# A change to a kernel

A Trainium2 kernel in raw Bass. Each change is traced through the code before it is run; then its result is given, and at the end why.

## The inputs

From the reference program:

~~~python
D_MODEL = 1024
BATCH = 1
SEQ = 2048
DEPTH = 1
CHUNK = 64
RMS_EPS = 1e-6
GDN_HEADS = 8
GDN_DK = 128
GDN_DV = 128
GDN_CONV = 4
SWA_HEADS = 16
SWA_KV_HEADS = 2
SWA_HEAD_DIM = 64
SWA_WINDOW = 128
SWA_BAND_CHUNKS = SWA_WINDOW // CHUNK
REL_BUCKETS = 32
REL_MAX_DIST = 128
GDN_QK_W = GDN_HEADS * GDN_DK
GDN_V_W = GDN_HEADS * GDN_DV
GDN_CONV_CH = 2 * GDN_QK_W + GDN_V_W
SWA_Q_W = SWA_HEADS * SWA_HEAD_DIM
SWA_KV_W = SWA_KV_HEADS * SWA_HEAD_DIM
IN_SPLITS = (GDN_QK_W, GDN_QK_W, GDN_V_W, GDN_HEADS, GDN_HEADS, GDN_V_W,
             SWA_Q_W, SWA_KV_W, SWA_KV_W, SWA_Q_W, D_MODEL, D_MODEL)
D_IN = sum(IN_SPLITS)
SPLIT_POINTS = tuple(int(v) for v in np.cumsum(IN_SPLITS)[:-1])
kernel_name = "hybrid_gdn_swa_sink_gated_merge"
_drawn_inputs = setup_inputs
def setup_inputs(seed: int = 0) -> dict:
    key = jax.random.key(seed)
    ks = jax.random.split(key, 14)
    f32 = jnp.float32
    nrm = jax.random.normal
    x = nrm(ks[0], (BATCH, SEQ, D_MODEL), f32)
    norm_w = 1.0 + 0.02 * nrm(ks[1], (DEPTH, D_MODEL), f32)
    w_in = nrm(ks[2], (DEPTH, D_MODEL, D_IN), f32) * D_MODEL ** -0.5
    conv_w = nrm(ks[3], (DEPTH, GDN_CONV, GDN_CONV_CH), f32) * GDN_CONV ** -0.5
    a_log = jnp.log(jax.random.uniform(ks[4], (DEPTH, GDN_HEADS), f32, minval=1.0, maxval=16.0))
    dt = jnp.exp(jax.random.uniform(ks[5], (DEPTH, GDN_HEADS), f32,
                                    minval=math.log(1e-3), maxval=math.log(1e-1)))
    dt_bias = dt + jnp.log(-jnp.expm1(-dt))
    gdn_norm_w = 1.0 + 0.02 * nrm(ks[6], (DEPTH, GDN_DV), f32)
    attn_sinks = nrm(ks[7], (DEPTH, SWA_HEADS), f32)
    w_o_a = nrm(ks[8], (DEPTH, GDN_V_W, D_MODEL), f32) * GDN_V_W ** -0.5
    w_o_b = nrm(ks[9], (DEPTH, SWA_Q_W, D_MODEL), f32) * SWA_Q_W ** -0.5
    w_out = nrm(ks[10], (DEPTH, D_MODEL, D_MODEL), f32) * D_MODEL ** -0.5
    rel_bias = 0.5 * nrm(ks[11], (REL_BUCKETS, SWA_HEADS), f32)
    final_norm_w = 1.0 + 0.02 * nrm(ks[12], (D_MODEL,), f32)
    return {"x": x, "norm_w": norm_w, "w_in": w_in, "conv_w": conv_w, "a_log": a_log,
            "dt_bias": dt_bias, "gdn_norm_w": gdn_norm_w, "attn_sinks": attn_sinks,
            "w_o_a": w_o_a, "w_o_b": w_o_b, "w_out": w_out, "rel_bias": rel_bias,
            "final_norm_w": final_norm_w}
def setup_inputs(seed=0):
    import zlib
    import numpy as np
    out = dict(_drawn_inputs(seed))
    spreads = {}
    factors = {'norm_w': 4.999, 'gdn_norm_w': 8.0, 'attn_sinks': 8.0, 'final_norm_w': 2.887}
    for name, (base, spread) in spreads.items():
        noise = np.random.default_rng([zlib.crc32(name.encode()), seed]).standard_normal(out[name].shape)
        drawn = base * np.exp(spread * noise) if base else spread * noise
        out[name] = __import__('jax').numpy.asarray(drawn.astype(out[name].dtype))
    for name, factor in factors.items():
        out[name] = (out[name] * factor).astype(out[name].dtype)
    return out
~~~

## The kernel

This version passes the check below. Parts that the changes do not touch are left out, as marked.

~~~python
from contextlib import ExitStack
import numpy as np
import concourse.bass as bass
from concourse import mybir
P = 128
D = 1024
KT = D // P
SEQ = 2048
TB = 512
NB = SEQ // TB
NT = TB // P
H = 8
CH = 64
NC = TB // CH
DH = 64
CONV = 4
TILE = KT * P
EPS = 1e-6
NEG = -3.0e38
LEVELS = 6
HEAD_TILES = 6
PRO_TILES = 3
GATE_TILES = 2 * KT
OUT_TILES = 8
FILL_GATES = 6
SLOTS = 3
F32 = mybir.dt.float32
F32R = mybir.dt.float32r
ALU = mybir.AluOpType
ACT = mybir.ActivationFunctionType
AX = mybir.AxisListType.X
IDENT, UPTO, AFTER, NEGSTRICT, ONES = range(5)
G, BETA, EGC, EGL, ETAIL = range(5)
def tile_uses():
    uses = [("pro", 0, i) for i in range(PRO_TILES)]
    for b in range(NB):
        uses += [("head", b, i) for i in range(H * HEAD_TILES)]
        uses += [("gate", b, i) for i in range(GATE_TILES)]
        uses += [("ya", b, i) for i in range(KT)]
        uses += [("yb", b, i) for i in range(KT)]
        if b + 1 < NB:
            uses += [("pro", b + 1, i) for i in range(PRO_TILES)]
        uses += [("out", b, i) for i in range(OUT_TILES)]
    return uses
USES = tile_uses()
USE = {use: n for n, use in enumerate(USES)}
WEIGHTS = list(dict.fromkeys((kind, i) for kind, _, i in USES))
WEIGHT = [WEIGHTS.index((kind, i)) for kind, _, i in USES]
TILES = len(WEIGHTS)
FRESH = [WEIGHT.index(f) == n for n, f in enumerate(WEIGHT)]
GEMM = [sum(kind != "out" for kind, _, _ in USES[:n]) for n in range(len(USES))]
def bank_of(n):
    return GEMM[n] % 2
def reads_before(n):
    return GEMM[n] // 2
def saves(n):
    return sum(FRESH[m] for m in range(n % SLOTS, n + 1, SLOTS))
def loads(n):
    return sum(not FRESH[m] for m in range(n % SLOTS, n + 1, SLOTS))
class Chain:
    def __init__(self, eng, sem, base):
        self.eng, self.sem, self.base, self.k = eng, sem, base, 0
    def inc(self, ins):
        self.k += 1
        ins.then_inc(self.sem, 1)
    def sync(self):
        self.eng.wait_ge(self.sem, self.base + self.k)
    def link(self, ins):
        self.inc(ins)
        self.sync()
def build_program(nc, x, w_tiles, norm_w, gdn_norm_w, decay_bias, step_const, bias, final_w, masks, saved, out):
    with ExitStack() as ctx:
        def sb(name, shape, dt=F32):
            return ctx.enter_context(nc.sbuf_tensor(name, shape, dt))
        def sem(name, n=None):
            if n is None:
                return ctx.enter_context(nc.semaphore(name))
            return [ctx.enter_context(nc.semaphore(f"{name}{i}")) for i in range(n)]
        hT_hi = sb("hT_hi", [P, KT, TB], F32R)
        hT_lo = sb("hT_lo", [P, KT, TB], F32R)
        oa_hi = sb("oa_hi", [P, H, TB], F32R)
        oa_lo = sb("oa_lo", [P, H, TB], F32R)
        ob_hi = sb("ob_hi", [P, H, TB], F32R)
        ob_lo = sb("ob_lo", [P, H, TB], F32R)
        w_raw = sb("w_raw", [P, 2, TILE])
        w_sl = sb("w_sl", [P, SLOTS, 2, TILE], F32R)
        area1 = sb("area1", [P, 7 * TB])
        area2 = sb("area2", [P, 15 * TB])
        kb = sb("kb", [P, CH + TB])
        vb = sb("vb", [P, CH + TB])
        vwin = sb("vwin", [P, NC, P])
        zraw = sb("zraw", [P, 3, CONV - 1 + TB])
        hist = sb("hist", [P, H, 3, CONV - 1])
        za = sb("za", [P, 2, TB])
        zb = sb("zb", [P, 2, TB])
# ... lines 96 to 136 left out
        def scratch(i, n=1):
            return area2[:, i * TB:(i + n) * TB]
        def chunks(ap):
            return ap.rearrange("p (t c) -> p t c", t=NT)
        g_up = chunks(scratch(0))
        dec = chunks(scratch(1))
# ... lines 143 to 147 left out
        attn = dec
        kd = chunks(scratch(11))
        vr = chunks(scratch(12))
        o_sb = chunks(scratch(13))
        ez = [scratch(10), scratch(14)]
        lg = dec_n
        pts = dec_u
        x_sb = area2[:, 0:8 * TB].rearrange("p (t c) -> p t c", t=NT)
        y_out = x_sb
        junk_y = area2[:, 8 * TB:10 * TB]
        junk_x = zraw[:, :, :].rearrange("p i t -> p (i t)")[:, 0:D]
        h32 = [za[:, 1, :], zb[:, 1, :]]
        ba_t = zraw[:, :, :].rearrange("p i t -> p (i t)")[:, 0:TB]
        gate = [area1[:, i * TB:(i + 1) * TB] for i in (0, 1, 2, 6)] + [za[:, 0, :], zb[:, 0, :]]
        gate += [area1[:, i * TB:(i + 1) * TB] for i in (3, 4, 5)] + [scratch(i) for i in range(8, 15)]
        bank = [ctx.enter_context(nc.psum_tensor(f"bank{i}", [P, TB], F32)) for i in range(8)]
        def bch(i):
            return bank[i][:, :].rearrange("p (t c) -> p t c", t=NT)
        const_in = sem("const_in")
        zeroed = sem("zeroed")
        const_ready = sem("const_ready")
        raw_in = sem("raw_in", 2)
        hi_ready = sem("hi_ready")
        lo_ready = sem("lo_ready")
        w_saved = sem("w_saved", SLOTS)
        w_in = sem("w_in", SLOTS)
        tile_done = sem("tile_done")
        z_read = sem("z_read", 2)
        x_landed = sem("x_landed")
        x_ssq = sem("x_ssq")
        x_mean = sem("x_mean")
        x_rstd = sem("x_rstd")
        x_normed = sem("x_normed")
        xt_done = sem("xt_done")
        h32_ready = sem("h32_ready")
        h_hi = sem("h_hi")
        h_lo = sem("h_lo")
        ba_done = sem("ba_done")
        ba_read = sem("ba_read")
        vwin_t = sem("vwin_t")
        vwin_ready = sem("vwin_ready")
        pre_exp = sem("pre_exp")
        exps = sem("exps")
        sp_in = sem("sp_in")
        lns = sem("lns")
        g_ready = sem("g_ready")
        cums = sem("cums")
        ecums = sem("ecums")
        step_in = sem("step_in")
        conv_ready = sem("conv_ready", 3)
# ... lines 198 to 244 left out
        pts_ready = sem("pts_ready", 2)
        pv_done = sem("pv_done", 2)
        pv_read = sem("pv_read", 2)
        merged_ready = sem("merged_ready")
        m_hi = sem("m_hi")
        m_lo = sem("m_lo")
        x2_landed = sem("x2_landed")
        res_half = sem("res_half")
        res_ready = sem("res_ready")
        y_ssq = sem("y_ssq")
        y_mean = sem("y_mean")
        y_rstd = sem("y_rstd")
        y_ready2 = sem("y_final")
        y_stored = sem("y_stored")
        dve_init, dve_pro, dve_proj, dve_head = sem("dve_init"), sem("dve_pro"), sem("dve_proj"), sem("dve_head")
        dve_out = sem("dve_out")
        act_pro = sem("act_pro")
        DVE_PRO, DVE_HEAD, DVE_PROJ, ACT_PRO = 11, 21, 10, 3
        def after(eng, s, n):
            if n > 0:
                eng.wait_ge(s, n)
        block = ctx.enter_context(nc.Block())
        @block.sync
        def _(sp):
            def load_raw(f):
                after(sp, lo_ready, f - 1)
                sp.dma_start(w_raw[:, f % 2, :], w_tiles[f]).then_inc(raw_in[f % 2], 16)
            load_raw(0)
            load_raw(1)
            for n in range(len(USES)):
                s, f = n % SLOTS, WEIGHT[n]
                if FRESH[n]:
                    sp.wait_ge(lo_ready, f + 1)
                    sp.dma_start(saved[f], w_sl[:, s, :, :].rearrange("p a n -> p (a n)").bitcast(F32)).then_inc(w_saved[s], 16)
                    if f + 2 < TILES:
                        load_raw(f + 2)
                else:
                    if FRESH[n - SLOTS]:
                        sp.wait_ge(w_saved[s], 16 * saves(n - SLOTS))
                    first = WEIGHT.index(f)
                    sp.wait_ge(w_saved[first % SLOTS], 16 * saves(first))
                    sp.wait_ge(tile_done, n - SLOTS + 1)
                    sp.dma_start(w_sl[:, s, :, :].rearrange("p a n -> p (a n)").bitcast(F32), saved[f]).then_inc(w_in[s], 16)
        @block.gpsimd
        def _(pool):
            pool.memset(kb[:, :], 0.0).then_inc(zeroed, 1)
            pool.memset(vb[:, :], 0.0).then_inc(zeroed, 1)
            pool.memset(qbd[:, :, :, :], 0.0).then_inc(zeroed, 1)
            pool.memset(s_all[:, :, :], 0.0).then_inc(zeroed, 1)
            pool.memset(hist[:, :, :, :], 0.0).then_inc(zeroed, 1)
            pool.memset(half[:, :], -0.5).then_inc(zeroed, 1)
            pool.wait_ge(zeroed, 6)
            def low_part(n):
                f, s = WEIGHT[n], n % SLOTS
                pool.wait_ge(hi_ready, f + 1)
                pool.tensor_tensor(w_sl[:, s, 1, :], w_raw[:, f % 2, :], w_sl[:, s, 0, :].bitcast(F32),
                                   ALU.subtract).then_inc(lo_ready, 1)
            fresh = iter([n for n in range(len(USES)) if FRESH[n]])
            def low(count):
                for _ in range(count):
                    for n in [next(fresh, None)]:
                        if n is not None:
                            low_part(n)
            def power(dst, src, n, src_ready, value, ready):
                pool.wait_ge(src_ready, value)
                pool.tensor_tensor(dst, src, half[:, 0:n], ALU.pow).then_inc(ready, 1)
            def decays(par, n1):
                pool.wait_ge(sc_ready, n1)
                pool.tensor_tensor(g_up, mk[:, UPTO:UPTO + 1, :].to_broadcast([P, NT, P]),
                                   scs[:, par, G, :, None].to_broadcast([P, NT, P]), ALU.mult).then_inc(gup_ready, 1)
            def head(par, n1, last):
                power(rk[:, :], ssk[:, :], NT, ssk_ready, n1, rk_ready)
                pool.wait_ge(dec_ready, n1)
                pool.tensor_tensor(dec_n, dec, mk[:, NEGSTRICT:NEGSTRICT + 1, :].to_broadcast([P, NT, P]),
                                   ALU.mult).then_inc(decn_ready, 1)
                low(2)
                if not last:
                    pool.wait_ge(dec_done, n1)
                    decays(1 - par, n1 + 1)
                low(2)
                power(rqo[:, :, :].rearrange("p a t -> p (a t)"), qo[:, :, :].rearrange("p a t -> p (a t)"), 2 * NT,
                      qo_ready, n1, rqo_ready)
                low(2)
            low(SLOTS)
            power(st4[:, 4:8], st4[:, 8:12], NT, x_mean, 1, x_rstd)
            pool.wait_ge(const_in, 16 * 6)
            low(HEAD_TILES)
            for b in range(NB):
                after(pool, y_stored, b * 16)
                decays(0, b * H + 1)
                if b == 0:
                    low(SLOTS)
                for h in range(H):
                    head(h % 2, b * H + h + 1, h == H - 1)
                low(GATE_TILES - FILL_GATES - SLOTS - 1)
                if b + 1 < NB:
                    power(st4[:, 4:8], st4[:, 8:12], NT, x_mean, b + 2, x_rstd)
                if b == 0:
                    low(TILES)
                power(sty[:, 4:8], sty[:, 8:12], NT, y_mean, b + 1, y_rstd)
        @block.scalar
        def _(act):
            def load_x(j):
                act.dma_start(x_sb, x[j]).then_inc(x_landed, 16)
            load_x(0)
            act.dma_start(mk[:, :, :], masks).then_inc(const_in, 16)
            act.dma_start(nw[:, :], norm_w).then_inc(const_in, 16)
            act.dma_start(gnw[:, :], gdn_norm_w).then_inc(const_in, 16)
            act.dma_start(db[:, :, :], decay_bias).then_inc(const_in, 16)
            act.dma_start(bias_sb[:, 0, :, :], bias[0]).then_inc(const_in, 16)
            act.dma_start(fw[:, :], final_w).then_inc(const_in, 16)
            def high_part(n):
                f, s = WEIGHT[n], n % SLOTS
                act.wait_ge(raw_in[f % 2], 16 * (f // 2 + 1))
                if n >= SLOTS and FRESH[n - SLOTS]:
                    act.wait_ge(w_saved[s], 16 * saves(n - SLOTS))
                act.activation(w_sl[:, s, 0, :], w_raw[:, f % 2, :], ACT.Copy).then_inc(hi_ready, 1)
            def product(n):
                act.wait_ge(tile_done, n + 1)
                if n + SLOTS < len(USES) and FRESH[n + SLOTS]:
                    high_part(n + SLOTS)
            def rounds(n):
                return n + SLOTS < len(USES) and FRESH[n + SLOTS]
            for n in range(SLOTS):
                high_part(n)
            def square_x(j):
                act.wait_ge(x_landed, (j + 1) * 16)
                after(act, zraw_free, j * H)
                for t in range(NT):
                    act.activation(junk_x, x_sb[:, t, :], ACT.Square, accum_out=st4[:, t:t + 1]).then_inc(x_ssq, 1)
                    act.wait_ge(x_ssq, j * NT + (t + 1))
            def h_high(j, k):
                if j:
                    act.wait_ge(tile_done, USE["gate", j - 1, GATE_TILES - 1] + 1)
                act.wait_ge(h32_ready, j * KT + k + 1)
                act.activation(hT_hi[:, k, :], h32[k % 2], ACT.Copy).then_inc(h_hi, 1)
            square_x(0)
            act.wait_ge(const_in, 16 * 6)
            act.wait_ge(zeroed, 6)
            act.activation(nea[:, :], db[:, 0, :], ACT.Exp).then_inc(const_ready, 1)
            for k in range(KT):
                h_high(0, k)
            def prologue(b):
                n = USE["pro", b, 0]
                b1 = b + 1
                ch = Chain(act, act_pro, b * ACT_PRO)
                product(n)
                act.activation(ba_t, bank[bank_of(n)][:, :], ACT.Copy).then_inc(z_read[bank_of(n)], 1)
                yield
                after(act, ot_done, b * H)
                ch.inc(act.activation(kb[:, 0:CH], kb[:, TB:TB + CH], ACT.Copy))
                ch.link(act.activation(vb[:, 0:CH], vb[:, TB:TB + CH], ACT.Copy))
                product(n + 1)
                act.activation(kb[:, CH:CH + TB], bank[bank_of(n + 1)][:, :], ACT.Copy).then_inc(z_read[bank_of(n + 1)], 1)
                yield
                act.wait_ge(pre_exp, b1)
                ch.inc(act.activation(pa[:, 2, :, :], ba[:, :, 0:H], ACT.Exp, scale=-1.0))
                act.activation(pa[:, 3, :, :], pa[:, 1, :, :], ACT.Exp).then_inc(exps, 1)
                product(n + 2)
                act.activation(vb[:, CH:CH + TB], bank[bank_of(n + 2)][:, :], ACT.Copy).then_inc(z_read[bank_of(n + 2)], 1)
                act.wait_ge(sp_in, b1)
                act.activation(pa[:, 1, :, :], pa[:, 4, :, :], ACT.Ln).then_inc(lns, 1)
                yield
                for v, bk in enumerate((7, 6)):
                    act.wait_ge(vwin_t, b * 2 + v + 1)
                    act.activation(vwin[:, v * NT:(v + 1) * NT, :], bch(bk), ACT.Copy).then_inc(vwin_ready, 1)
                yield
                act.wait_ge(cums, b1)
# ... lines 413 to 416 left out
            def project(b, h):
                par, n1, n = h % 2, b * H + h + 1, USE["head", b, h * HEAD_TILES]
                after(act, head_dve_done, n1 - 2)
                after(act, ot_done, n1 - 2)
                act.dma_start(stc[:, par, :], step_const[h]).then_inc(step_in, 16)
                act.dma_start(bias_sb[:, par, :, :], bias[n1 - 1]).then_inc(step_in, 16)
                def conv_exp(i):
                    act.wait_ge(conv_ready[i], n1)
                    act.activation(ez[i % 2], qkv[:, par, i, :], ACT.Tanh, scale=0.5).then_inc(tanh_z[i], 1)
                def conv_in(i):
                    bk = bank_of(n + i)
                    product(n + i)
                    act.activation(zraw[:, i, CONV - 1:], bank[bk][:, :], ACT.Copy).then_inc(z_read[bk], 1)
                def silu_done(k):
                    if n1 > 1:
                        before = USE["head", b if h else b - 1, (h - 1) % H * HEAD_TILES + k]
                        act.wait_ge(z_read[bank_of(before)], reads_before(before) + 1)
                after(act, zraw_free, n1 - 1)
                conv_in(0)
                yield
# ... lines 437 to 448 left out
                zq = bank[bk][:, :].rearrange("p (c t) -> p c t", c=NC)
                act.activation(qbd[0:DH, par, :, 0:CH], zq[0:DH], ACT.Copy, scale=DH ** -0.5)
                act.activation(qbd[DH:P, par, :, CH:P], zq[DH:P], ACT.Copy, scale=DH ** -0.5).then_inc(z_read[bk], 1)
                yield
                act.wait_ge(silu_ready[0], n1)
# ... lines 454 to 460 left out
            def gates(b, js):
                for j in js:
                    n = USE["gate", b, j]
                    product(n)
                    act.activation(gate[j], bank[bank_of(n)][:, :], ACT.Tanh, scale=0.5).then_inc(z_read[bank_of(n)], 1)
                    yield
                    if j == 1:
                        yield
            def last_fill(b):
                act.wait_ge(head_dve_done, b * H + H - 1)
                act.wait_ge(ot_done, b * H + H - 1)
                yield from gates(b, range(FILL_GATES))
            def head(par, n1, fill):
                n4, n5, n7 = ((n1 - 1) * i for i in (NT, LEVELS - 1, LEVELS + 1))
                sc = scs[:, par, :, :]
                def squares(dst, src, ready, i, junk):
                    act.wait_ge(tr_done[i], n1)
                    for t in range(NT):
                        ins = act.activation(junk[:, t, :], src[:, t, :], ACT.Square,
                                             accum_out=dst[:, t:t + 1])
                    ins.then_inc(ready, 1)
                def scaled(dst, src, scale, ready):
                    for t in range(NT):
                        ins = act.activation(dst[:, t, :], src[:, t, :], ACT.Copy, scale=scale[:, t:t + 1])
                    ins.then_inc(ready, 1)
                def p_copy(l):
                    act.wait_ge(p_done, n7 + (l + 1))
                    act.activation(p_sb[l % 2], bch(5), ACT.Copy).then_inc(p_ready, 1)
                def pt_copy(l):
                    act.wait_ge(pt_done, n5 + l)
                    if l == 2:
                        act.wait_ge(tt_ready, n7 + 1)
                    act.activation(pt_sb[l % 2], bch(6), ACT.Copy).then_inc(pt_ready, 1)
                squares(ssq[:, 1, :], bch(3), ssq_ready[1], 1, tt_sb[1])
                act.wait_ge(dec_done, n1)
# ... lines 496 to 510 left out
                def softmax_exp(g):
                    act.wait_ge(nmx_ready[g], n1)
                    for t in range(NT):
                        act.activation(lg[:, t, :], lg[:, t, :], ACT.Exp, bias=nmx[:, t:t + 1],
                                       accum_out=psum_row[:, t:t + 1])
                    act.activation(esink[:, :], nmx[:, :], ACT.Exp, bias=sink).then_inc(exp_ready[g], 1)
                def probs_copy(g):
                    act.wait_ge(prt_done[g], n1)
                    act.activation(pts, bch(4), ACT.Copy).then_inc(pts_ready[g], 1)
                p_copy(3)
                pt_copy(3)
# ... lines 522 to 530 left out
                def state(t):
                    act.wait_ge(qs_done, n4 + (t + 1))
                    act.activation(o1_sb[:, t % 2, :], bank[2][:, 0:P], ACT.Copy, scale=sc[:, EGC, t:t + 1]
                                   ).then_inc(o1_ready, 1)
                    act.wait_ge(y_done, n4 + (t + 1))
                    act.activation(y_sb[:, t % 2, :], bank[5][:, 0:P], ACT.Copy).then_inc(y_ready, 1)
                def square_o(t):
                    act.wait_ge(o_ready, n4 + (t + 1))
                    ins = act.activation(tt_sb[1][:, t, :], o_sb[:, t, :], ACT.Square, accum_out=sso[:, t:t + 1])
                    if t == NT - 1:
                        ins.then_inc(sso_ready, 1)
# ... lines 542 to 566 left out
            for b in range(NB):
# ... lines 568 to 570 left out
                    def fill(n):
                        for _ in range(n):
                            next(gen, None)
# ... lines 574 to 593 left out
                for c in range(KT):
# ... lines 595 to 597 left out
                    act.wait_ge(merged_ready, b * KT + c + 1)
                    act.activation(oa_hi[:, c, :], gate[2 * c], ACT.Copy, scale=0.5).then_inc(m_hi, 1)
                pro = prologue(b1) if more else iter(())
                next(pro, None)
# ... lines 602 to 618 left out
                for _ in first:
                    pass
            act.wait_ge(y_stored, NB * 16)
        @block.vector
        def _(dve):
            dve.wait_ge(zeroed, 6)
            def copy(dst, src):
                return dve.tensor_scalar(dst, src, 1.0, None, ALU.mult)
            def norm_x(j):
                dve.wait_ge(x_ssq, (j + 1) * NT)
                dve.tensor_scalar(st4[:, 8:12], st4[:, 0:4], 1.0 / D, EPS, ALU.mult, ALU.add).then_inc(x_mean, 1)
                dve.wait_ge(x_rstd, j + 1)
                for t in range(NT):
                    ins = dve.tensor_scalar(x_sb[:, t, :], x_sb[:, t, :], st4[:, 4 + t:5 + t], None, ALU.mult)
                ins.then_inc(x_normed, 1)
            def h_scaled(j, k):
                kk = j * KT + k
                dve.wait_ge(xt_done, kk + 1)
                if k >= 2:
                    dve.wait_ge(h_hi, kk - 1)
                    dve.wait_ge(h_lo, kk - 1)
                dve.tensor_scalar(h32[k % 2], bank[2 + k % 6][:, :], nw[:, k:k + 1], None, ALU.mult).then_inc(h32_ready, 1)
            def h_low(j, k):
                kk = j * KT + k
                dve.wait_ge(h_hi, kk + 1)
                dve.wait_ge(h32_ready, kk + 1)
                dve.tensor_tensor(hT_lo[:, k, :], h32[k % 2], hT_hi[:, k, :].bitcast(F32), ALU.subtract).then_inc(h_lo, 1)
# ... lines 646 to 682 left out
            def scalars(b, h):
                n1 = b * H + h + 1
                dve.wait_ge(ecums, b + 1)
                copy(scs[:, h % 2, :, :], sc_all[:, :, :, h]).then_inc(sc_ready, 1)
# ... lines 687 to 689 left out
                def silu(i, z, dst, ready):
                    dve.wait_ge(tanh_z[i], n1)
                    dve.scalar_tensor_tensor(dst, ez[i % 2], 1.0, z, ALU.add, ALU.mult).then_inc(ready, 1)
                    yield
# ... lines 694 to 724 left out
            def head(b, hh, fill):
# ... lines 726 to 761 left out
                def add_tt(l):
                    dve.wait_ge(tt_ready, n7 + l)
                    dve.wait_ge(tt_done, n6 + l)
                    dve.tensor_tensor(tt_sb[l % 2], bch(7), tt_sb[(l - 1) % 2], ALU.add).then_inc(tt_ready, 1)
# ... lines 766 to 779 left out
                def quotient(g):
                    dve.wait_ge(exp_ready[g], n1)
                    ch.link(dve.tensor_tensor(den[:, :], psum_row[:, :], esink[:, :], ALU.add))
                    ch.link(dve.reciprocal(rden[:, :], den[:, :]))
                    dve.tensor_tensor(lg, lg, rden[:, :, None].to_broadcast([P, NT, P]), ALU.mult).then_inc(prob_ready[g], 1)
                def gated(g):
                    dve.wait_ge(z_read[bank_of(zb_n)], reads_before(zb_n) + 1)
                    dve.wait_ge(pv_done[g], n1)
                    part = slice(g * NT * CH, (g + 1) * NT * CH)
                    for lo, hi in ((0, CH), (CH, P)):
                        zg = zb[lo:hi, par, part].rearrange("p (u t) -> p u t", u=NT)
                        ins = dve.tensor_tensor(zg, bch(3)[lo:hi, :, lo:hi], zg, ALU.mult)
                    ins.then_inc(pv_read[g], 1)
# ... lines 793 to 806 left out
                for t in range(NT):
# ... lines 808 to 810 left out
                    if t == 0:
                        logits(1)
                    else:
                        fill(1)
                    dve.wait_ge(s_ready if t else s0_ready, n4 + t if t else n1)
                    dve.wait_ge(ds_done, n4 + (t + 1))
                    dve.scalar_tensor_tensor(s_cur[:, (t + 1) % 2, :], s_cur[:, t % 2, :], sc[:, EGL, t:t + 1], bank[6][:, 0:P],
# ... lines 818 to 832 left out
                    if t < NT - 1:
                        fill(1 if t else 2)
                dve.wait_ge(s_ready, n4 + NT)
                ch.inc(copy(s_all[:, hh, :], s_cur[:, 0, :]))
# ... lines 837 to 854 left out
            prologue(0)
            for i, _ in enumerate(project(0, 0)):
                if i == 9:
                    scalars(0, 0)
            for b in range(NB):
                b1 = b + 1
                more = b + 1 < NB
                for h in range(H):
                    gen = project(b, h + 1) if h + 1 < H else iter(())
                    def fill(n):
                        for _ in range(n):
                            next(gen, None)
                    head(b, h, fill)
                if more:
                    norm_x(b1)
                for c in range(KT):
                    if more and c < KT // 2:
                        h_scaled(b1, 2 * c)
                        h_scaled(b1, 2 * c + 1)
                    n, g = USE["ya", b, c], USE["gate", b, 2 * c]
                    dve.wait_ge(z_read[bank_of(g)], reads_before(g) + 1)
                    dve.wait_ge(tile_done, n + 1)
                    dve.scalar_tensor_tensor(gate[2 * c], gate[2 * c], 1.0, bank[bank_of(n)][:, :], ALU.add, ALU.mult
                                             ).then_inc(z_read[bank_of(n)], 1)
                    if more and c < KT // 2:
                        h_low(b1, 2 * c)
                        h_low(b1, 2 * c + 1)
                def merged_low(c):
                    dve.wait_ge(m_hi, b * KT + c + 1)
                    dve.scalar_tensor_tensor(oa_lo[:, c, :], gate[2 * c], 0.5, oa_hi[:, c, :].bitcast(F32), ALU.mult, ALU.subtract
                                             ).then_inc(m_lo, 1)
                for c in range(KT):
                    n, g = USE["yb", b, c], USE["gate", b, 2 * c + 1]
                    dve.wait_ge(z_read[bank_of(g)], reads_before(g) + 1)
                    dve.wait_ge(tile_done, n + 1)
                    dve.scalar_tensor_tensor(gate[2 * c + 1], gate[2 * c + 1], 1.0, bank[bank_of(n)][:, :], ALU.add, ALU.mult
                                             ).then_inc(z_read[bank_of(n)], 1)
# ... lines 892 to 901 left out
                for half_n in range(2):
                    dve.wait_ge(tile_done, USE["out", b, half_n * NT + NT - 1] + 1)
                    for t in range(NT):
                        half_row = y_out[:, t, half_n * TB:(half_n + 1) * TB]
                        ins = dve.tensor_tensor(half_row, bank[OUT_BANKS[half_n][t]][:, :], half_row, ALU.add)
                    ins.then_inc(res_ready if half_n else res_half, 1)
                first = project(b1, 0) if more else iter(())
                for _ in range(4):
                    next(first, None)
                dve.wait_ge(y_ssq, b1 * NT)
                dve.tensor_scalar(sty[:, 8:12], sty[:, 0:4], 1.0 / D, EPS, ALU.mult, ALU.add).then_inc(y_mean, 1)
                dve.wait_ge(y_rstd, b1)
                for t in range(NT):
                    ins = dve.scalar_tensor_tensor(y_out[:, t, :], y_out[:, t, :], sty[:, 4 + t:5 + t], fw[:, :], ALU.mult, ALU.mult)
                ins.then_inc(y_ready2, 1)
                for _ in first:
                    pass
        @block.tensor
        def _(pe):
            def split_mm(dst, a_hi, a_lo, b_hi, b_lo, first, last):
                pe.matmul(dst, a_hi, b_hi, start=first, stop=False)
                pe.matmul(dst, a_hi, b_lo, start=False, stop=False)
                return pe.matmul(dst, a_lo, b_hi, start=False, stop=last)
            def weights(n):
                if FRESH[n]:
                    pe.wait_ge(lo_ready, WEIGHT[n] + 1)
                else:
                    pe.wait_ge(w_in[n % SLOTS], 16 * loads(n))
            def gemm_steps(n, v_hi, v_lo, arriving=False):
                s, bk = n % SLOTS, bank_of(n)
                weights(n)
                after(pe, z_read[bk], reads_before(n))
                for k in range(KT):
                    if arriving:
                        pe.wait_ge(h_hi, k + 1)
                        pe.wait_ge(h_lo, k + 1)
                    c = slice(k * P, (k + 1) * P)
                    last = split_mm(bank[bk][:, :], w_sl[:, s, 0, c], w_sl[:, s, 1, c], v_hi[:, k, :], v_lo[:, k, :], k == 0, k == KT - 1)
                    if k == KT - 1:
                        last.then_inc(tile_done, 1)
                    yield
            def gemm(n, v_hi, v_lo, arriving=False):
                for _ in gemm_steps(n, v_hi, v_lo, arriving):
                    pass
            ident = mk[:, IDENT, :]
            def transpose_x(j, k):
                bk = 2 + k % 6
                if k >= 6:
                    pe.wait_ge(h32_ready, j * KT + k - 5)
                for t in range(NT):
                    ins = pe.transpose(bank[bk][:, t * P:(t + 1) * P], x_sb[:, t, k * P:(k + 1) * P], ident)
                ins.then_inc(xt_done, 1)
            def values_window(b):
                pe.wait_ge(z_read[bank_of(USE["pro", b, 2])], reads_before(USE["pro", b, 2]) + 1)
                pe.wait_ge(ba_read, b + 1)
                for g, bk in enumerate((7, 6)):
                    for t in range(NT):
                        c = (g * NT + t) * CH
                        ins = pe.transpose(bank[bk][:, t * P:(t + 1) * P], vb[:, c:c + P], ident)
                    ins.then_inc(vwin_t, 1)
            def beta_decay(b):
                pe.wait_ge(z_read[bank_of(USE["pro", b, 0])], reads_before(USE["pro", b, 0]) + 1)
                pe.wait_ge(h32_ready, (b + 1) * KT)
                for t in range(NT):
                    ins = pe.transpose(bank[6][:, t * P:(t + 1) * P], ba_t[:, t * P:(t + 1) * P], ident)
                ins.then_inc(ba_done, 1)
            def sum_decays(b):
                pe.wait_ge(g_ready, b + 1)
                pe.wait_ge(vwin_ready, b * 2 + 1)
                gs = sc_all[:, G, :, :].rearrange("p t h -> p (t h)")
                for i, m in enumerate((UPTO, ONES, AFTER)):
                    ins = pe.matmul(bank[7][:, i * NT * H:(i + 1) * NT * H], mk[:, m, :], gs, start=True, stop=True)
                ins.then_inc(cums, 1)
            def project(b, h):
                for k in range(HEAD_TILES):
                    yield from gemm_steps(USE["head", b, h * HEAD_TILES + k], hT_hi, hT_lo)
            def gates(b):
                for j in range(FILL_GATES):
                    yield from gemm_steps(USE["gate", b, j], hT_hi, hT_lo)
            def head(b, par, n1, fill):
                n4, n6, n7 = ((n1 - 1) * i for i in (NT, LEVELS, LEVELS + 1))
                q, k, vv = (qkv[:, par, i, :] for i in range(3))
                def transposes(i, src):
                    pe.wait_ge(silu_ready[i], n1)
                    for t in range(NT):
                        ins = pe.transpose(bch(2 + i)[:, t, :], src[:, t * P:(t + 1) * P], ident)
                    ins.then_inc(tr_done[i], 1)
# ... lines 989 to 993 left out
                for dst, src, done in ((bch(6), k, kk_done), (bch(7), q, qk_done)):
# ... lines 995 to 997 left out
                    ins.then_inc(done, 1)
                after(pe, head_dve_done, n1 - 1)
                transposes(2, vv)
                fill(9)
                def square(l):
                    pe.wait_ge(p_ready, n7 + l)
                    pe.wait_ge(pt_ready, n6 + l)
                    for t in range(NT):
                        ins = pe.matmul(bch(5)[:, t, :], pt_sb[(l - 1) % 2][:, t, :], p_sb[(l - 1) % 2][:, t, :], start=True, stop=True)
                    ins.then_inc(p_done, 1)
                    if l < LEVELS:
                        for t in range(NT):
                            ins = pe.matmul(bch(6)[:, t, :], p_sb[(l - 1) % 2][:, t, :], pt_sb[(l - 1) % 2][:, t, :], start=True, stop=True)
                        ins.then_inc(pt_done, 1)
                def accumulate(l):
                    pe.wait_ge(p_ready, n7 + (l + 1))
                    pe.wait_ge(tt_ready, n7 + l)
                    if l == 1:
                        pe.wait_ge(attn_ready, n1)
                    for t in range(NT):
                        ins = pe.matmul(bch(7)[:, t, :], p_sb[l % 2][:, t, :], tt_sb[(l - 1) % 2][:, t, :], start=True, stop=True)
                    ins.then_inc(tt_done, 1)
                def logits(g):
                    if g:
                        pe.wait_ge(pv_read[0], n1)
                    else:
                        pe.wait_ge(kd_ready, n1)
                    for t in range(NT):
                        cc = g * NT + t
                        ins = pe.matmul(bch(3)[:, t, :], qbd[:, par, cc, :], kb[:, cc * CH:cc * CH + P], start=True, stop=True)
                    ins.then_inc(lg_done[g], 1)
                def probs(g):
                    pe.wait_ge(prob_ready[g], n1)
                    pe.wait_ge(vr_ready if g == 0 else pts_ready[0], n1)
                    for t in range(NT):
                        ins = pe.transpose(bch(4)[:, t, :], lg[:, t, :], ident)
                    ins.then_inc(prt_done[g], 1)
                def values(g):
                    pe.wait_ge(vwin_ready, (b + 1) * 2)
                    pe.wait_ge(pts_ready[g], n1)
                    for t in range(NT):
                        ins = pe.matmul(bch(3)[:, t, :], vwin[:, g * NT + t, :], pts[:, t, :], start=True, stop=True)
                    ins.then_inc(pv_done[g], 1)
# ... lines 1041 to 1071 left out
                for t in range(NT):
                    c = slice(t * P, (t + 1) * P)
                    pe.wait_ge(s_ready if t else s0_ready, n4 + t if t else n1)
                    pe.matmul(bank[5][:, 0:P], k[:, c], s_cur[:, t % 2, :], start=True, stop=True).then_inc(ks_done, 1)
                    if t:
# ... lines 1077 to 1111 left out
            gemm(n + 2, hT_hi, hT_lo)
            for i, _ in enumerate(project(0, 0)):
                if i == KT - 1:
                    values_window(0)
                elif i == 2 * KT - 1:
                    sum_decays(0)
            for b in range(NB):
                more = b + 1 < NB
                pe.wait_ge(vwin_ready, (b + 1) * 2)
                pe.wait_ge(ecums, b + 1)
                after(pe, res_ready, b)
                for h in range(H):
                    gen = project(b, h + 1) if h + 1 < H else gates(b)
                    def fill(n):
                        for _ in range(n):
                            next(gen, None)
                    head(b, h % 2, b * H + h + 1, fill)
                for j in range(FILL_GATES, GATE_TILES):
                    gemm(USE["gate", b, j], hT_hi, hT_lo)
                    if more and j == GATE_TILES - 2:
                        pe.wait_ge(x_normed, b + 2)
                        for k in range(6):
                            transpose_x(b + 1, k)
                pe.wait_ge(head_dve_done, (b + 1) * H)
                for c in range(KT):
                    gemm(USE["ya", b, c], oa_hi, oa_lo)
                    if more and c in (1, 2):
                        transpose_x(b + 1, c + 5)
                for c in range(KT):
# ... lines 1141 to 1149 left out
                for half_n in range(2):
                    for q in range(NT):
                        n = USE["out", b, half_n * NT + q]
                        s = n % SLOTS
                        weights(n)
                        if half_n == 0:
                            pe.wait_ge(m_hi, b * KT + 2 * q + 2)
                            pe.wait_ge(m_lo, b * KT + 2 * q + 2)
                        for t in range(NT):
                            if half_n and q == 0 and t == 0 and more:
                                pe.wait_ge(vwin_ready, (b + 2) * 2)
                                pe.wait_ge(ecums, b + 2)
                            if half_n and q == 0 and t == 2:
                                pe.wait_ge(res_half, b + 1)
                            for kk in range(2):
# ... lines 1165 to 1167 left out
                                ins = split_mm(bank[OUT_BANKS[half_n][t]][:, :], oa_hi[:, k, c], oa_lo[:, k, c],
                                               w_sl[:, s, 0, wc], w_sl[:, s, 1, wc], k == 0, k == KT - 1)
                        ins.then_inc(tile_done, 1)
                        if more and half_n == 0:
                            if q == 0:
                                values_window(b + 1)
# ... lines 1174 to 1178 left out
OUT_BANKS = ((2, 3, 4, 5), (6, 7, 2, 3))
def relative_buckets():
    nb, dist = 16, 128
    rel = np.arange(2 * CH)[None, :] - CH - np.arange(CH)[:, None]
    n = np.abs(rel)
    exact = nb // 2
    large = exact + (np.log(np.maximum(n, 1) / exact) / np.log(dist / exact) * (nb - exact)).astype(np.int32)
    return ((rel > 0) * nb + np.where(n < exact, n, np.minimum(large, nb - 1))).astype(np.int32)
def kernel(x, norm_w, w_in, conv_w, a_log, dt_bias, gdn_norm_w, attn_sinks, w_o_a, w_o_b, w_out, rel_bias, final_norm_w):
    import concourse.bacc as bacc
    from concourse.bass_utils import run_bass_kernel_spmd
    x, norm_w, w_in, conv_w, a_log, dt_bias, gdn_norm_w, attn_sinks, w_o_a, w_o_b, w_out, rel_bias, final_norm_w = (
        np.asarray(a) for a in (x, norm_w, w_in, conv_w, a_log, dt_bias, gdn_norm_w, attn_sinks, w_o_a, w_o_b, w_out,
                                rel_bias, final_norm_w))
    f32 = np.float32
    w = w_in[0]
    at = np.cumsum([0, D, D, D, H, H, D, D, 2 * DH, 2 * DH, D, D, D])
    (qa, ka, va, b_a, a_a, z_a, qb, kb_, vb_, z_b, g_a, g_b) = (w[:, at[i]:at[i + 1]] for i in range(12))
    def tile(m):
        return m.reshape(KT, P, P).transpose(1, 0, 2).reshape(P, TILE)
    def head(m, h):
        return m[:, h * P:(h + 1) * P]
    pair = np.arange(D).reshape(2, H, DH).transpose(1, 0, 2).reshape(-1)
    qb, z_b, wob = qb[:, pair], z_b[:, pair], w_o_b[0][pair]
    ba_w = np.concatenate([b_a, a_a, np.zeros((D, P - 2 * H), f32)], axis=1)
    tiles = [tile(ba_w), tile(kb_), tile(vb_)]
    for h in range(H):
        tiles += [tile(head(m, h)) for m in (qa, ka, va, qb, z_a, z_b)]
    for c in range(KT):
        tiles += [tile(head(m, c)) for m in (g_a, g_b)]
    for m in (w_o_a[0], wob):
        tiles += [tile(head(m, c)) for c in range(KT)]
    for n in range(2):
        for q in range(NT):
            m = w_out[0][2 * q * P:(2 * q + 2) * P, n * TB:(n + 1) * TB]
            tiles.append(m.reshape(2, P, TB).transpose(1, 0, 2).reshape(P, TILE))
    w_tiles = np.stack(tiles)
    conv = conv_w[0].reshape(CONV, 3, H, P).transpose(2, 3, 1, 0).reshape(H, P, 3 * CONV)
    sinks = np.repeat(attn_sinks[0].reshape(2, H).T, CH, axis=1)[:, :, None]
    step_const = np.concatenate([conv, sinks], axis=2)
    full = rel_bias[relative_buckets()].transpose(2, 0, 1)
    full = full.reshape(2, H, CH, P).transpose(1, 0, 2, 3).reshape(H, P, P)
    bias = np.empty((NB, H, P, 2, P), f32)
    bias[:, :, :, 0] = full
    bias[:, :, :, 1] = full
    bias[0, :, :, 0, 0:CH] = NEG
    bias = bias.reshape(NB * H, P, 2, P)
    i = np.arange(P)
    masks = np.stack([np.eye(P), i[:, None] <= i[None, :], i[:, None] > i[None, :], -1.0 * (i[:, None] < i[None, :]),
                      np.ones((P, P))]).astype(f32).transpose(1, 0, 2)
    xb = x[0].reshape(NB, NT, P, D).transpose(0, 2, 1, 3)
    ins = {
        "x": xb,
        "w_tiles": w_tiles,
        "norm_w": norm_w[0].reshape(KT, P).T,
        "gdn_norm_w": gdn_norm_w[0][:, None],
        "decay_bias": np.broadcast_to(np.stack([a_log[0], dt_bias[0]])[None], (P, 2, H)),
        "step_const": step_const,
        "bias": bias,
        "final_w": np.broadcast_to(final_norm_w[None], (P, D)),
        "masks": masks,
    }
    nc = bacc.Bacc("TRN2", target_bir_lowering=False, num_devices=1, dynamic_dma_scratch_size=1024)
    arrays, args = {}, []
    for name, a in ins.items():
        a = np.ascontiguousarray(a)
        arrays[f"in_{name}"] = a
        args.append(nc.dram_tensor(f"in_{name}", a.shape, mybir.dt.from_np(a.dtype), kind="ExternalInput").ap())
    out = nc.dram_tensor("out_y", (NB, P, NT, D), F32, kind="ExternalOutput").ap()
    saved = nc.dram_tensor("saved_w", (TILES, P, 2 * TILE), F32, kind="Internal").ap()
    build_program(nc, *args, saved, out)
    res = run_bass_kernel_spmd(nc, [arrays], core_ids=[0])
    y = res.results[0]["out_y"]
    return np.ascontiguousarray(y.transpose(0, 2, 1, 3)).reshape(1, SEQ, D)
~~~

## The check

Each version is built for the chip and then run in the instruction-level simulator with its race detector on. The run must end, and the outputs must be finite and agree with the reference within bounds. A version can fail by a data race, a semaphore race, a deadlock, NaN or inf, wrong values, a read of memory that it has not written, or a refusal by the build. The simulator fills memory that was never written with NaN and refuses most reads of bytes that still belong to an earlier tile. The race detector takes semaphore waits and drains, with what follows from them, as order. Queue order serves between TensorE's matmuls and transposes, except in the row-tile case below; on another engine it does not order a compute instruction's write after an earlier compute instruction's read, whatever the distance. It also counts as data races, when nothing orders them, two engines on one PSUM bank and 32-partition quadrant, reads included; two matmuls from different row tiles of one tiling mode into one bank and quadrant; and two Pool instructions in which different Q7 cores both read or both write the same 16 partitions, the cores being counted from each operand's start partition. A wait on an engine's compute instruction covers its earlier compute instructions. Most reads of SBUF or PSUM bytes last written under another tensor's name are refused, padding included.

## Change 1, to the kernel above

~~~diff
--- before.py
+++ after.py
@@ -47,16 +47,11 @@
 WEIGHTS = list(dict.fromkeys((kind, i) for kind, _, i in USES))
 WEIGHT = [WEIGHTS.index((kind, i)) for kind, _, i in USES]
 TILES = len(WEIGHTS)
-FRESH = [WEIGHT.index(f) == n for n, f in enumerate(WEIGHT)]
 GEMM = [sum(kind != "out" for kind, _, _ in USES[:n]) for n in range(len(USES))]
 def bank_of(n):
     return GEMM[n] % 2
 def reads_before(n):
     return GEMM[n] // 2
-def saves(n):
-    return sum(FRESH[m] for m in range(n % SLOTS, n + 1, SLOTS))
-def loads(n):
-    return sum(not FRESH[m] for m in range(n % SLOTS, n + 1, SLOTS))
 class Chain:
     def __init__(self, eng, sem, base):
         self.eng, self.sem, self.base, self.k = eng, sem, base, 0
@@ -68,7 +63,7 @@
     def link(self, ins):
         self.inc(ins)
         self.sync()
-def build_program(nc, x, w_tiles, norm_w, gdn_norm_w, decay_bias, step_const, bias, final_w, masks, saved, out):
+def build_program(nc, x, w_tiles, norm_w, gdn_norm_w, decay_bias, step_const, bias, final_w, masks, out):
     with ExitStack() as ctx:
         def sb(name, shape, dt=F32):
             return ctx.enter_context(nc.sbuf_tensor(name, shape, dt))
@@ -169,8 +164,6 @@
         raw_in = sem("raw_in", 2)
         hi_ready = sem("hi_ready")
         lo_ready = sem("lo_ready")
-        w_saved = sem("w_saved", SLOTS)
-        w_in = sem("w_in", SLOTS)
         tile_done = sem("tile_done")
         z_read = sem("z_read", 2)
         x_landed = sem("x_landed")
@@ -266,25 +259,9 @@
         block = ctx.enter_context(nc.Block())
         @block.sync
         def _(sp):
-            def load_raw(f):
-                after(sp, lo_ready, f - 1)
-                sp.dma_start(w_raw[:, f % 2, :], w_tiles[f]).then_inc(raw_in[f % 2], 16)
-            load_raw(0)
-            load_raw(1)
             for n in range(len(USES)):
-                s, f = n % SLOTS, WEIGHT[n]
-                if FRESH[n]:
-                    sp.wait_ge(lo_ready, f + 1)
-                    sp.dma_start(saved[f], w_sl[:, s, :, :].rearrange("p a n -> p (a n)").bitcast(F32)).then_inc(w_saved[s], 16)
-                    if f + 2 < TILES:
-                        load_raw(f + 2)
-                else:
-                    if FRESH[n - SLOTS]:
-                        sp.wait_ge(w_saved[s], 16 * saves(n - SLOTS))
-                    first = WEIGHT.index(f)
-                    sp.wait_ge(w_saved[first % SLOTS], 16 * saves(first))
-                    sp.wait_ge(tile_done, n - SLOTS + 1)
-                    sp.dma_start(w_sl[:, s, :, :].rearrange("p a n -> p (a n)").bitcast(F32), saved[f]).then_inc(w_in[s], 16)
+                after(sp, lo_ready, n - 1)
+                sp.dma_start(w_raw[:, n % 2, :], w_tiles[WEIGHT[n]]).then_inc(raw_in[n % 2], 16)
         @block.gpsimd
         def _(pool):
             pool.memset(kb[:, :], 0.0).then_inc(zeroed, 1)
@@ -295,14 +272,14 @@
             pool.memset(half[:, :], -0.5).then_inc(zeroed, 1)
             pool.wait_ge(zeroed, 6)
             def low_part(n):
-                f, s = WEIGHT[n], n % SLOTS
-                pool.wait_ge(hi_ready, f + 1)
-                pool.tensor_tensor(w_sl[:, s, 1, :], w_raw[:, f % 2, :], w_sl[:, s, 0, :].bitcast(F32),
+                s = n % SLOTS
+                pool.wait_ge(hi_ready, n + 1)
+                pool.tensor_tensor(w_sl[:, s, 1, :], w_raw[:, n % 2, :], w_sl[:, s, 0, :].bitcast(F32),
                                    ALU.subtract).then_inc(lo_ready, 1)
-            fresh = iter([n for n in range(len(USES)) if FRESH[n]])
+            tiles = iter(range(len(USES)))
             def low(count):
                 for _ in range(count):
-                    for n in [next(fresh, None)]:
+                    for n in [next(tiles, None)]:
                         if n is not None:
                             low_part(n)
             def power(dst, src, n, src_ready, value, ready):
@@ -328,19 +305,20 @@
             low(SLOTS)
             power(st4[:, 4:8], st4[:, 8:12], NT, x_mean, 1, x_rstd)
             pool.wait_ge(const_in, 16 * 6)
-            low(HEAD_TILES)
             for b in range(NB):
+                low(SLOTS if b else HEAD_TILES)
                 after(pool, y_stored, b * 16)
                 decays(0, b * H + 1)
-                if b == 0:
-                    low(SLOTS)
+                low(SLOTS)
                 for h in range(H):
                     head(h % 2, b * H + h + 1, h == H - 1)
                 low(GATE_TILES - FILL_GATES - SLOTS - 1)
                 if b + 1 < NB:
                     power(st4[:, 4:8], st4[:, 8:12], NT, x_mean, b + 2, x_rstd)
-                if b == 0:
-                    low(TILES)
+                low(1 + 2 * KT + OUT_TILES)
+                if b + 1 < NB:
+                    low(PRO_TILES)
+                low(0 if b + 1 == NB else SLOTS)
                 power(sty[:, 4:8], sty[:, 8:12], NT, y_mean, b + 1, y_rstd)
         @block.scalar
         def _(act):
@@ -354,17 +332,15 @@
             act.dma_start(bias_sb[:, 0, :, :], bias[0]).then_inc(const_in, 16)
             act.dma_start(fw[:, :], final_w).then_inc(const_in, 16)
             def high_part(n):
-                f, s = WEIGHT[n], n % SLOTS
-                act.wait_ge(raw_in[f % 2], 16 * (f // 2 + 1))
-                if n >= SLOTS and FRESH[n - SLOTS]:
-                    act.wait_ge(w_saved[s], 16 * saves(n - SLOTS))
-                act.activation(w_sl[:, s, 0, :], w_raw[:, f % 2, :], ACT.Copy).then_inc(hi_ready, 1)
+                s = n % SLOTS
+                act.wait_ge(raw_in[n % 2], 16 * (n // 2 + 1))
+                act.activation(w_sl[:, s, 0, :], w_raw[:, n % 2, :], ACT.Copy).then_inc(hi_ready, 1)
             def product(n):
                 act.wait_ge(tile_done, n + 1)
-                if n + SLOTS < len(USES) and FRESH[n + SLOTS]:
+                if n + SLOTS < len(USES):
                     high_part(n + SLOTS)
             def rounds(n):
-                return n + SLOTS < len(USES) and FRESH[n + SLOTS]
+                return n + SLOTS < len(USES)
             for n in range(SLOTS):
                 high_part(n)
             def square_x(j):
@@ -923,10 +899,7 @@
                 pe.matmul(dst, a_hi, b_lo, start=False, stop=False)
                 return pe.matmul(dst, a_lo, b_hi, start=False, stop=last)
             def weights(n):
-                if FRESH[n]:
-                    pe.wait_ge(lo_ready, WEIGHT[n] + 1)
-                else:
-                    pe.wait_ge(w_in[n % SLOTS], 16 * loads(n))
+                pe.wait_ge(lo_ready, n + 1)
             def gemm_steps(n, v_hi, v_lo, arriving=False):
                 s, bk = n % SLOTS, bank_of(n)
                 weights(n)
@@ -1245,8 +1218,7 @@
         arrays[f"in_{name}"] = a
         args.append(nc.dram_tensor(f"in_{name}", a.shape, mybir.dt.from_np(a.dtype), kind="ExternalInput").ap())
     out = nc.dram_tensor("out_y", (NB, P, NT, D), F32, kind="ExternalOutput").ap()
-    saved = nc.dram_tensor("saved_w", (TILES, P, 2 * TILE), F32, kind="Internal").ap()
-    build_program(nc, *args, saved, out)
+    build_program(nc, *args, out)
     res = run_bass_kernel_spmd(nc, [arrays], core_ids=[0])
     y = res.results[0]["out_y"]
     return np.ascontiguousarray(y.transpose(0, 2, 1, 3)).reshape(1, SEQ, D)
~~~

### Trace

1. The diff, hunk by hunk.
   - Head of file: `FRESH`, `saves` and `loads` go. `WEIGHT`, `GEMM` and `bank_of` stay.
   - `build_program` loses the parameter `saved`; semaphores `w_saved` and `w_in` go.
   - Sync queue: every use n is now loaded raw into `w_raw[:, n % 2, :]`, with `raw_in[n % 2]` raised by 16.
   - Pool: `low_part(n)` is indexed by n instead of f, runs for all uses, and the `low(...)` schedule is changed.
   - Scalar: `high_part` is indexed by n; `product` and `rounds` lose the FRESH term.
   - Tensor: `weights(n)` waits only on `lo_ready`.
   - Host: the DRAM tensor `saved_w` and its argument go.

2. The use list. The first prologue takes 0..2. Block 0 has head 3..50, gate 51..66, ya 67..74, yb 75..82, pro 83..85 and out 86..93. The period is 48+16+8+8+3+8 = 91, so block 1's head begins at 94. The last block has no pro tiles, so the total is 3 + 3·91 + 88 = 364.

3. Do the `low` counts cover exactly 0..363?
   - The opening `low(SLOTS)` does 0..2. Block 0's `low(HEAD_TILES)` does 3..8, then `low(SLOTS)` does 9..11.
   - Eight heads of 6 do 12..59. `low(16-6-3-1)` = 6 does 60..65. `low(1+16+8)` = 25 does 66..90, `low(3)` does 91..93, and the closing `low(3)` does 94..96.
   - Block 1 starts with `low(3)`, 97..99, then 100..102. Block 0 stood at 8 and 11 at these points; adding 91 gives 99 and 102. The offset is exact in every later block.
   - Block 3 has base 273. It ends at 273+90 = 363 with `low(0)`. All 364 are done and `next(tiles, None)` is never short.

4. Is `w_raw` overwritten early? The load of n runs `after(sp, lo_ready, n - 1)`, meaning low parts 0..n-2 are finished. Low part n-2 is the last reader of slot n % 2, and it waited on `hi_ready` n-1, so the Scalar read is finished too. Loads 0 and 1 have no wait and nothing before them. Load 2 waits for 1, load 100 for 99 and load 363 for 362. The buffer is safe on each trip.

5. Can two DMAs share a `raw_in` count? Load n on `raw_in[n % 2]` is issued after low part n-2, which follows a Scalar wait for `16 * ((n-2) // 2 + 1)`. The earlier DMA has therefore reached its full 16. For n=94 the wait is 16·48 = 768, from 48 loads of even n (0..94). The last odd load, 363, gives 16·182 = 2912. The count matches, and the Trainium skill's DMA page asks for one semaphore per in-flight slot, which holds with two slots.

6. Is `w_sl` slot n % 3 rewritten while TensorE reads it? `product(n)` waits `tile_done` ≥ n+1 and then runs `high_part(n + SLOTS)` into the same slot. TensorE matmuls complete in program order by the Trainium skill (TensorE page), and the increment sits on the last matmul. The pool's low write follows through `hi_ready` n + SLOTS + 1. The removed `w_saved` waits guarded a store that reads the slot; that store is gone, so nothing is left for them to protect.

7. Does TensorE read complete weights? `weights(n)` waits `lo_ready` ≥ n+1. The low part of n follows the high part of n, and the pool issues them in order of n. Both halves are written under the name `w_sl` as F32R by Scalar and Pool, as the fresh tiles were. Repeated uses take the same `w_tiles[WEIGHT[n]]`, so the values match the stored copy.

8. Are high parts issued in order of n on Scalar? `hi_ready` is counted, so order matters. In the unchanged kernel block 0 rounded fresh tiles through 93, so `product` ran in order through 90. The new cases are 91..93 and then the heads of block 1. `conv_in(i)` calls `product(n + i)` and `gates` calls `product(n)`. The calls on out tiles lie in the omitted lines 602 to 618, where `rounds` must be used since no printed line calls it; with the new `rounds` true they take all of block 0's out tiles. Their place ahead of the next `project` is not visible, and nothing printed contradicts it.

9. Could the pool's order close a cycle at the end of a block? The y `power` sits after low 94..96. These need `hi_ready` 95..97, hence products 91..93, hence `tile_done` 94, the last out tile. `res_ready` needs that same tile, so y statistics cannot exist sooner; no new dependency reaches backwards.

10. Does work before `y_mean` need tile 97? DVE advances `project(b1, 0)` by four steps before waiting `y_ssq`. The three conv tiles 94..96 are covered by the pool's `low(SLOTS)` ahead of the power. Tile 97 gets its low part only after `y_rstd`. If Scalar ran `product(97)` ahead of its y squares, the cycle would close; that order is in the omitted lines. The count of three in the new schedule fits the three conv tiles.

11. After the power, does the `y_stored` wait stall? Low 97..99 comes before `after(pool, y_stored, b * 16)`. It needs products 94..96, which are conv inputs. With 97..99 ready the whole projection of head 0 (94..99) can run while the store finishes. `decays` then waits `sc_ready`, which DVE gives after `ecums`. Low 100..102 follows, needing tiles 97..99. The order advances.

12. Mid-block: head h of block 1 does lows 103+6h onward, needing tiles 100+6h onward, the next head's tiles. The last head needs gates 0..5, which `last_fill` supplies. This is block 0's pattern shifted by 91, and block 0 already ran it with every tile fresh. The gates behind it, 60..65 shifted, come before the x `power`, again in block 0's order.

13. Build matters: `saved` is removed from signature, call and tensor together; no printed line still names `FRESH`, `saves`, `loads`, `w_in` or `w_saved` semaphores. The host argument `w_in` is a separate name and is still used. No on-chip space is added.

14. Weighing: slots, counters and totals close for all 364 uses. The riskiest new access is the rewrite of a `w_sl` slot by `high_part(n + SLOTS)`, closed by `act.wait_ge(tile_done, n + 1)`. The remaining doubt is a deadlock around tile 97 and the y statistics, in omitted lines. A pass is the forecast.

Verdict before the run: it passes the check (chance of passing: 80 in 100).

### Result

The version passed the check. It also gave the right result on a Trainium2 chip.

## Why change 1 passed

A near version deadlocked:

~~~text
DeadlockException: Deadlock detected!
simulate(): machine quiescent with 36 timeline(s) still parked — deadlock:
  core 0 I-1077: parked on SemWait { wait: SyncWait { sync_type: semaphore, id: 105, ant_name: Some("hi_ready"), wait_mode: sem_ge_imm, wait_value: Some(105), wait_reg: None }, receive_overhead_ns: 35 }
  core 0 I-18019: parked on SemWait { wait: SyncWait { sync_type: semaphore, id: 167, ant_name: Some("pt_ready"), wait_mode: sem_ge_imm, wait_value: Some(49), wait_reg: None }, receive_overhead_ns: 29 }
[cut]
~~~

From that version to this one:

~~~diff
--- before.py
+++ after.py
@@ -307,5 +307,5 @@
             pool.wait_ge(const_in, 16 * 6)
             for b in range(NB):
-                low(HEAD_TILES)
+                low(SLOTS if b else HEAD_TILES)
                 after(pool, y_stored, b * 16)
                 decays(0, b * H + 1)
~~~

The easiest place to break is the pool's count of low parts ahead of a head's own work. The Pool queue is issued in order, so a `low` that waits for a tile finished only behind that head's `power` and `dec_n` must not stand before them.

The closing `low(0 if b + 1 == NB else SLOTS)` of block 0 has already done 94..96. `low(SLOTS if b else HEAD_TILES)` then does 97..99, and the next `low(SLOTS)` does 100..102. Those need only products 97..99, head 0's own tiles (94..99).

The near version's `low(HEAD_TILES)` does 97..102, so the next three are 103..105. Low part 104 waits `hi_ready` 105. That needs `product(101)`, a tile of head 1, projected only by `fill` inside head 0. The message shows this wait of 105. The other, `pt_ready` 49, is n6 + 1 with n6 = 48: the first `pt_ready` of block 1, head 0. The waiting line may be a left-out one, since `square(1)` waits on `p_ready` first. That head likely waits on the pool's `dec_n`, which stands behind the parked low part; the chain between is partly left out. The rule comes from the code, with the message confirming the two ends.

The trace in hindsight. The forecast was right. Step 3 decided it by showing the counts repeat with offset 91, and steps 11 and 12 gave the dependencies: low 100..102 need tiles 97..99, and head h's lows from 103+6h need tiles from 100+6h. Step 8 gives too short a list of new cases: uses 83..85 repeat the prologue's weights and were not FRESH, so their high parts, issued by products 80..82, are new as well. 

Steps 8 and 10 rested on left-out lines: the use of `rounds` for the out tiles, and whether `product(97)` comes ahead of the y squares. The result settles both for this run. The trace did not say that three more low parts before head 0 would close a cycle, which the near run shows.

To carry over. When a hand-written in-order schedule of lookahead work is extended from the first block to all blocks, count the total already done at each block's start and check that the furthest item needs no product made inside the stage queued behind it.
